# Two-layer transformer stack with sparse, block and differential attention plus feed-forward layers

A Trainium2 kernel in Tile, and a series of changes to it. Each change is traced through the code, then its result is given.

Class `K` keeps the residual `x` in SBUF and runs feed-forward, `mixer` and `hybrid` attention stages on it, with the weights and activations of its projections split into F32R high and low parts for the matmuls. PSUM is shared by four tags, `acc` (4 banks), `S` (2), `T` (1) and `O` (1), which together take its 8 banks. In `mixer` and `hybrid` a `Fill` object holds projection and output items as generators; `fill.us`, `fill.until` and `fill.all` issue their matmuls before, between and after the attention steps `scores`, `weigh`, `turn` and `values` that `pipeline` calls per slot. Inside `tc.manual_schedule(engines=MANUAL)` the four compute engines take their instructions in the order the code writes them, and Tile adds the semaphores and gives out the slots. `to_residual` sets its last `held` chunks aside in `tail` and runs them in `end`, which `out_end()` calls after `fill.all()`.

## The inputs

The reference program's inputs, by name, type and shape:

~~~text
x: float32 [1, 256, 1024]
norm_ffn1: float32 [2, 1024]
w_ffn1_gate: float32 [2, 1024, 2816]
w_ffn1_up: float32 [2, 1024, 2816]
w_ffn1_down: float32 [2, 2816, 1024]
norm_mix: float32 [2, 1024]
w_in: float32 [2, 1024, 2840]
pos_ck: float32 [2, 32, 64]
w_ck1: float32 [2, 2048, 256]
w_ck2: float32 [2, 256, 64]
pos_cv: float32 [2, 32, 64]
w_cv1: float32 [2, 2048, 256]
w_cv2: float32 [2, 256, 64]
w_out: float32 [2, 1024, 1024]
norm_ffn2: float32 [2, 1024]
w_ffn2_gate: float32 [2, 1024, 2816]
w_ffn2_up: float32 [2, 1024, 2816]
w_ffn2_down: float32 [2, 2816, 1024]
norm_final: float32 [1024]
positions_2: int32 [1, 256]
attn_norm_2: float32 [2, 1024]
w_in_2: float32 [2, 1024, 5444]
gate_bias_2: float32 [2, 2048]
a_q_norm_2: float32 [2, 64]
a_k_norm_2: float32 [2, 64]
idx_k_norm_2: float32 [2, 64]
b_q_norm_2: float32 [2, 64]
b_k_norm_2: float32 [2, 64]
diff_lambda_2: float32 [2, 4, 64]
b_subln_2: float32 [2, 128]
w_up_a_2: float32 [2, 512, 1024]
w_up_b_2: float32 [2, 512, 1024]
w_out_2: float32 [2, 1024, 1024]
ffn_norm_2: float32 [2, 1024]
w_ffn_in_2: float32 [2, 1024, 5632]
w_ffn_out_2: float32 [2, 2816, 1024]
~~~

## The kernel

This version passes the check below. Parts that the changes do not touch are left out, as marked.

~~~python
import math
from contextlib import ExitStack, nullcontext
import concourse.bass as bass
import concourse.tile as tile
from concourse import mybir
from concourse._compat import with_exitstack
from concourse.masks import make_identity
F32 = mybir.dt.float32
F32R = mybir.dt.float32r
BF16 = mybir.dt.bfloat16
I32 = mybir.dt.int32
AF = mybir.ActivationFunctionType
ALU = mybir.AluOpType
AX = mybir.AxisListType
ENG = mybir.EngineType
MANUAL = {ENG.PE, ENG.Activation, ENG.DVE, ENG.Pool}
PSUM = bass.MemoryType.PSUM
DEPTH = 2
S = 256
D = 1024
KT = 8
FF = 2816
NF = FF // 128
EPS = 1e-6
NEG = -1e30
MARK = -3e30
GC = math.sqrt(2.0 / math.pi)
LAM_INIT = [0.8 - 0.6 * math.exp(-0.3 * l) for l in range(DEPTH)]
TWO_PI_PARTS = (6.28125, 0.0019340515136718750, 1.2554228305816650e-06, 6.9531186e-10)
class K:
    def __init__(self, ctx, tc, a, out, n_stage=99, first=0):
        self.ctx, self.tc, self.nc = ctx, tc, tc.nc
        self.a, self.out = a, out
        self.n_stage, self.first = n_stage, first
    def pools(self):
        ctx, tc = self.ctx, self.tc
        self.cp = ctx.enter_context(tc.tile_pool(name="cp", bufs=1))
        self.xp = ctx.enter_context(tc.tile_pool(name="xp", bufs=1))
        self.wp = ctx.enter_context(tc.tile_pool(name="wp", bufs=4))
        self.sp = ctx.enter_context(tc.tile_pool(name="sp", bufs=2))
        self.pp = ctx.enter_context(tc.tile_pool(name="pp", bufs=1, space=PSUM))
    def acc(self, shape=None):
        t = self.pp.tile([128, 512], F32, tag="acc", name="acc", bufs=4)
        return t
    def psS(self):
        return self.pp.tile([128, 512], F32, tag="S", name="psS", bufs=2)
    def psT(self):
        return self.pp.tile([128, 512], F32, tag="T", name="psT", bufs=1)
    def psO(self):
        return self.pp.tile([128, 512], F32, tag="O", name="psO", bufs=1)
    def small(self, n, tag):
        return self.sp.tile([128, n], F32, tag=tag, name=tag, bufs=2)
    def first_consts(self):
        nc, a, cp = self.nc, self.a, self.cp
        self.ident = cp.tile([128, 128], F32, name="ident")
        make_identity(nc, self.ident)
        self.neghalf = cp.tile([128, 16], F32, name="neghalf")
        nc.gpsimd.memset(self.neghalf, -0.5)
        one = self.op.tile([128, 2], F32, name="one")
        nc.gpsimd.memset(one, 1.0)
        nc.gpsimd.tensor_tensor(one, one, self.neghalf[:, 0:2], op=ALU.pow)
        self.x = self.xp.tile([128, 2, D], F32, name="x")
        self.rows = self.op.tile([64, 128], F32, name="rows")
        rows0 = self.op.tile([16, 128], F32, name="rows0")
# ... lines 65 to 68 left out
        self.gcol = cp.tile([128, 5, DEPTH, KT], F32, name="gcol")
# ... lines 70 to 74 left out
    def loads(self):
# ... lines 76 to 79 left out
        rows2 = self.rows2 = self.op.tile([106, 128], F32, name="rows2")
# ... lines 81 to 85 left out
        self.rope1 = cp.tile([128, 2, 2, 16], F32, name="rope1")
        ld(self.rope1, a["rope1"])
        self.pi = self.op.tile([2, 128], I32, name="pi")
        ld(self.pi, a["positions_2"].rearrange("b (t p) -> (b t) p", t=2))
        self.fr = self.op.tile([128, 32], F32, name="fr")
        ld(self.fr, a["freq2"].partition_broadcast(128))
        self.gains2 = cp.tile([128, 5, DEPTH, 64], F32, name="gains2")
        for i, n in enumerate(("a_q_norm_2", "a_k_norm_2", "idx_k_norm_2", "b_q_norm_2", "b_k_norm_2")):
            ld(self.gains2[:, i], a[n].rearrange("l d -> (l d)").partition_broadcast(128))
        self.dl = self.op.tile([128, DEPTH, 4, 64], F32, name="dl")
# ... lines 96 to 99 left out
    def more_consts(self):
        nc, a, cp = self.nc, self.a, self.cp
        self.identb = cp.tile([128, 128], BF16, name="identb")
        nc.vector.tensor_copy(self.identb, self.ident)
        self.caus = cp.tile([128, 256], BF16, name="caus")
# ... lines 105 to 109 left out
        self.hbias = cp.tile([128, DEPTH, 16], F32, name="hbias")
        self.subln = cp.tile([128, DEPTH], F32, name="subln")
        self.posT = cp.tile([128, 2, DEPTH, 16], F32, name="posT")
        self.gfin = cp.tile([128, KT], F32, name="gfin")
# ... lines 114 to 128 left out
        self.cmask = cp.tile([128, 2, 16], F32, name="cmask")
        self.cvalid = cp.tile([128, 2, 16], F32, name="cvalid")
# ... lines 131 to 137 left out
        self.sel = cp.tile([128, 2, 32], F32, name="sel")
        idv = self.ident.rearrange("p (a b) -> p a b", a=2)
        nc.vector.tensor_tensor(self.sel, idv[:, :, 0:32], idv[:, :, 32:64], op=ALU.add)
    def wraw(self, src, shape, pieces=1):
        t = self.wp.tile([128] + shape, F32, tag="raw", name="raw", bufs=3)
# ... lines 143 to 151 left out
    def weights(self, src, shape, pieces=1):
        nc = self.nc
        with self.tc.high_priority(self.ahead) if self.ahead else nullcontext():
            raw = self.wraw(src, shape, pieces)
            hi = self.wp.tile([128] + shape, F32R, tag="hi", name="hi", bufs=4)
            lo = self.wp.tile([128] + shape, F32R, tag="lo", name="lo", bufs=4)
# ... lines 158 to 180 left out
    def behind(self, ins):
# ... lines 182 to 184 left out
        return es
    def split(self, hi, lo, src):
        nc = self.nc
        nc.scalar.activation(hi, src, AF.Copy)
        nc.vector.tensor_tensor(lo, src, hi.bitcast(F32), op=ALU.subtract)
# ... lines 190 to 192 left out
    def to_residual(self, yh, yl, w, nk, scale, after, held=2, fill=False):
# ... lines 194 to 217 left out
        tail = []
        def end():
            for t, n in after.order:
                for c, hl in tail:
                    for _ in part(c, hl, t, (n,)):
                        pass
                xs = self.x[:, t, n * 512 : (n + 1) * 512]
                nc.vector.scalar_tensor_tensor(xs, accs[t, n], scale, xs, op0=ALU.mult, op1=ALU.add)
                after(t, n)
        def run(c, hl):
            if c < nch - held:
                for t in range(2):
                    yield from part(c, hl, t, (0, 1))
            else:
                tail.append((c, hl))
# ... lines 233 to 240 left out
    def ffn(self, pr, wg, wu, wd, scale, after, start=None, load=None, extra=None):
# ... lines 242 to 244 left out
        with tc.tile_pool(name="ffn", bufs=2) as fp:
            gh = fp.tile([128, NF, S], F32R, name="gh", bufs=1)
            gl = fp.tile([128, NF, S], F32R, name="gl", bufs=1)
            def product(w, c, n, banks, first):
                cs = slice(c * 512, c * 512 + n * 128)
                for h in range(2):
# ... lines 251 to 267 left out
            def total(bank, name):
                low = fp.tile([128, S], F32, tag="low", name="low")
                nc.scalar.copy(low, bank[:, S : 2 * S])
                v = fp.tile([128, S], F32, tag=name, name=name, bufs=5)
                nc.vector.tensor_tensor(v, bank[:, 0:S], low, op=ALU.add)
                return v
            for c in range((NF + 3) // 4):
# ... lines 275 to 283 left out
                for j in range(n):
                    g = total(banks[j], "g")
                    nc.gpsimd.tensor_tensor(g, g, pr.rbc, op=ALU.mult)
                    th = fp.tile([128, S], F32, name="th")
# ... lines 288 to 292 left out
                for j in range(n):
# ... lines 294 to 296 left out
                    hh = fp.tile([128, S], F32, name="hh")
# ... lines 298 to 309 left out
        def run(hl):
            ps = [self.acc() for t in range(2)]
            for h in range(2):
                for t in range(2):
                    ts_ = slice(t * 128, (t + 1) * 128)
                    for j in range(4):
                        k = 4 * h + j
                        self.mm3(
                            ps[t][:, 0:n], pr.xh[:, k, ts_], pr.xl[:, k, ts_], hl[h][0][:, j, :], hl[h][1][:, j, :],
                            start=k == 0, stop=k == KT - 1,
                        )
                        yield 3 * (n / 2400 + 0.013)
            done(ps)
        return name, chunks, 16, run, None
    def proj(self, w, c0, n, xh, xl):
# ... lines 325 to 339 left out
        return ps
    def heads_T(self, dst, src, t, bank, scale=None):
        nc = self.nc
        ps = bank()
        for r in range(4):
            nc.tensor.transpose(ps[:, r * 128 : (r + 1) * 128], src[:, t, r * 128 : (r + 1) * 128], self.ident)
        o = dst[:, :, t * 128 : (t + 1) * 128]
        pv = ps.rearrange("p (r q) -> p r q", r=4)
        if t == 0:
            nc.scalar.activation(o, pv, AF.Copy, scale=1.0 if scale is None else scale)
        else:
            nc.vector.tensor_scalar(o, pv, 1.0 if scale is None else scale, None, op0=ALU.mult)
    def scores_exp(self, pool, qk, mask):
        nc = self.nc
        p = pool.tile([128, 2, 384], F32, tag="P", name="P", bufs=2)
        nm = pool.tile([128, 4], F32, name="nm", bufs=4)
        sm = pool.tile([128, 4], F32, name="sm", bufs=4)
# ... lines 357 to 374 left out
    def p_T(self, pool, p, n, k1):
        nc = self.nc
        k0 = self.psT()
        pt = pool.tile([128, n, 384], F32, tag="PT", name="PT", bufs=2)
        for i in range(n):
            nc.tensor.transpose(k0[:, 256 * i : 256 * i + 128], p[:, i, 256:384], self.ident)
            nc.tensor.transpose(k0[:, 256 * i + 128 : 256 * i + 256], p[:, i, 0:128], self.ident)
        nc.scalar.copy(pt[:, :, 0:256], k0[:, 0 : 256 * n].rearrange("p (i q) -> p i q", i=n))
        def rest(k1):
            for i in range(n):
                nc.tensor.transpose(k1[:, 128 * i : 128 * i + 128], p[:, i, 128:256], self.ident)
            nc.vector.tensor_copy(pt[:, :, 256:384], k1[:, 0 : 128 * n].rearrange("p (i q) -> p i q", i=n))
        if k1 is None:
            return pt, lambda: rest(self.psT())
        rest(k1)
        return pt, None
    def attend(self, pool, qk, vs, mask, coef, bank, end, start=True, stop=True):
        nc = self.nc
        st = {}
        def scores():
            st["p"] = self.scores_exp(pool, qk(), mask)
        def weigh():
            p, sm = st["p"]
            c = coef(sm)
            for i in range(2):
                nc.vector.tensor_scalar(p[:, i, 0:256], p[:, i, 0:256], c[:, i : i + 1], None, op0=ALU.mult)
            nc.vector.tensor_tensor(
                p[:, :, 256:384], p[:, :, 256:384], c[:, 2:4, None].to_broadcast([128, 2, 128]), op=ALU.mult
            )
        def turn():
            st["o"] = bank()
            st["pt"], rest = self.p_T(pool, st["p"][0], 2, st["o"][:, 256:512] if start else None)
            return rest
        def values():
            o, pt, v = st["o"], st["pt"], vs()
            oo = [o[64 * i : 64 * i + 64, 0:256] for i in range(2)]
            for i in range(2):
                nc.tensor.matmul(oo[i], v[i][0], pt[:, i, 0:256], start=start, stop=False)
            for i in range(2):
                nc.tensor.matmul(oo[i][:, 128:256], v[i][1], pt[:, i, 256:384], start=False, stop=stop)
            end(o)
        return scores, weigh, turn, values
    def pipeline(self, fill, slots, post, f1, f2, f3):
        for n in range(2):
            slots[n][0]()
            fill.tick(0.85)
            fill.us(2.2)
            slots[n][1]()
        fill.us(0.6)
        for n, (_, _, turn, values) in enumerate(slots):
            rest = turn()
            fill.tick(0.45 if rest else 0.65)
            fill.us(f1)
            if rest:
                rest()
                fill.tick(0.2)
                fill.us(0.9)
            values()
            fill.tick(0.65)
            if n in post:
                post[n]()
                fill.tick(0.45)
            if n + 2 < len(slots):
                slots[n + 2][0]()
                fill.tick(0.85)
            fill.us(f2 - 0.4 if rest else f2)
            if n + 2 < len(slots):
                slots[n + 2][1]()
            fill.us(f3 - 0.5 if rest else f3)
    def rope_part(self, pool, dst, src, h):
        nc = self.nc
        t1 = pool.tile([128, 2, h, 16], F32, tag="r1", name="r1")
        t2 = pool.tile([128, 2, h, 16], F32, tag="r2", name="r2")
        cos = self.rope1[:, :, 0, None, :]
        sin = self.rope1[:, :, 1, None, :]
        nc.gpsimd.tensor_tensor(t1, src[:, :, :, 0:16], cos.to_broadcast([128, 2, h, 16]), op=ALU.mult)
        nc.gpsimd.tensor_tensor(
            t2[:, :, :, 0:8], src[:, :, :, 8:16], sin[:, :, :, 0:8].to_broadcast([128, 2, h, 8]), op=ALU.mult
        )
        nc.gpsimd.tensor_tensor(
            t2[:, :, :, 8:16], src[:, :, :, 0:8], sin[:, :, :, 8:16].to_broadcast([128, 2, h, 8]), op=ALU.mult
        )
        nc.gpsimd.tensor_tensor(dst[:, :, :, 0:16], t1, t2, op=ALU.add)
    def mixer(self, l, pr, after):
# ... lines 459 to 461 left out
        with tc.tile_pool(name="mix", bufs=1) as mp, ExitStack() as es:
            def evac(ps, dst, n, c0=0):
                for t in range(2):
                    if t == 0:
                        nc.scalar.activation(dst[:, t, :], ps[t][:, c0 : c0 + n], AF.Copy, scale=rstd[:, t : t + 1])
                    else:
                        nc.vector.tensor_scalar(
                            dst[:, t, :], ps[t][:, c0 : c0 + n], rstd[:, t : t + 1], None, op0=ALU.mult
                        )
            oh = mp.tile([128, 8, S], F32R, name="oh")
            ol = mp.tile([128, 8, S], F32R, name="ol")
            kcb = mp.tile([128, 32], F32, name="kcb")
            vcb = mp.tile([128, 2, 128], F32, name="vcb")
# ... lines 475 to 479 left out
            kv = mp.tile([128, 2, 512], F32, name="kv")
            evac(ps, kv, 512)
            kw = mp.tile([128, 2, 280], F32, name="kw")
            gt = mp.tile([128, 2, 24], F32, name="gt")
            gr = mp.tile([128, 2, 24], F32, name="gr")
            cp = es.enter_context(tc.tile_pool(name="cmp", bufs=1))
# ... lines 486 to 489 left out
            def windows(ps):
# ... lines 491 to 495 left out
                rope2(kw[:, :, 0:128])
            def rope2(src):
                s4 = src.rearrange("p t (g d) -> p t g d", g=2)
                self.rope_part(mp, s4, s4, 2)
            def queries(ps):
                q = tok["q"] = mp.tile([128, 2, 512], F32, tag="tok", name="q", bufs=3)
# ... lines 502 to 506 left out
            def moba_in(name, rope):
                def done(ps):
                    m = tok[name] = mp.tile([128, 2, 512], F32, tag="tok", name=name, bufs=3)
# ... lines 510 to 514 left out
            def keys():
                for src in (kv[:, :, 256:384], kw[:, :, 0:128]):
                    pst = self.psT()
                    for t in range(2):
                        nc.tensor.transpose(pst[:, t * 128 : (t + 1) * 128], src[:, t, :], self.ident)
                    kt = mp.tile([128, S], F32, name="kt", tag="kt", bufs=2)
                    nc.vector.tensor_copy(kt, pst[:, 0:256])
                    kT.append(kt)
                    yield
# ... lines 524 to 531 left out
            def plain(sm):
                c = mp.tile([128, 4], F32, name="c", bufs=4)
# ... lines 534 to 536 left out
            def nsa(r, i):
                v, c0 = ((kv, 384), (kw, 128))[i - 1]
                gs = [slice(64 * g, 64 * g + 64) for g in range(2)]
                def bank():
                    if i == 1:
                        tok["o"] = self.psO()
                    return tok["o"]
                def end(o):
                    if i == 2:
                        nc.tensor.matmul(
                            o[:, 0:256], vcb[:, r % 2, :], tok["pcT"][:, r // 2, :], start=False, stop=True,
                        )
                        self.split(oh[:, r, :], ol[:, r, :], o[:, 0:256])
                return self.attend(
                    mp, lambda: [(qrT[h, r, :], kT[i - 1][h, :]) for h in gs],
                    lambda: [[v[:, t, c0 + 64 * g : c0 + 64 * g + 64] for t in range(2)] for g in range(2)],
                    self.caus, gated(r, i), bank, end, start=i == 1, stop=False,
                )
            def moba(k):
                return self.attend(
                    mp, lambda: [(mq[64 * j : 64 * j + 64, k, :], mk[64 * j : 64 * j + 64, k, :]) for j in range(2)],
                    lambda: [
                        [tok["mv"][:, t, (2 * k + j) * 64 : (2 * k + j) * 64 + 64] for t in range(2)] for j in range(2)
                    ],
                    self.caus, plain, self.psO,
                    lambda o: self.split(oh[:, 4 + k, :], ol[:, 4 + k, :], o[:, 0:256]),
                )
            w_out = a["w_out"][l]
# ... lines 565 to 575 left out
            fill = Fill([
                self.proj_item("kw", w_in, 1024, 280, pr, windows),
                self.proj_item("q", w_in, 0, 512, pr, queries),
                self.proj_item("mq", w_in, 1304, 512, pr, moba_in("mq", True)),
                self.proj_item("mk", w_in, 1816, 512, pr, moba_in("mk", True)),
                self.proj_item("mv", w_in, 2328, 512, pr, moba_in("mv", False)),
            ] + out)
            fill.prime()
            es.enter_context(tc.manual_schedule(engines=MANUAL))
            rope2(kv[:, :, 256:384])
            next(blocks)
            fill.us(2.5)
            next(blocks)
            fill.until("kw")
            next(blocks, None)
            next(comp)
            fill.us(4.5)
            next(comp)
            fill.until("q")
            kt_ = keys()
            fill.us(0.7)
            next(kt_)
            fill.us(0.7)
            next(kt_)
            qT, qrT, mq, mk = (mp.tile([128, 4, S], F32, tag="T4", name=n, bufs=4) for n in ("qT", "qrT", "mqT", "mkT"))
            fill.us(0.7)
            q = tok["q"]
            self.heads_T(qT, q, 0, self.psT, 0.125)
# ... lines 604 to 613 left out
            self.heads_T(qrT, q, 0, self.psT, 0.125)
            self.heads_T(qrT, q, 1, self.psO, 0.125)
            fill.us(1.0)
            probs = self.cmp_probs(mp, cp, qT, kcb, gt, tok)
            next(probs)
            fill.us(1.2)
            next(probs)
            slots = [nsa(r, i) for r in range(4) for i in (1, 2)] + [moba(k) for k in range(4)]
            post = {
                0: lambda: next(probs, None),
                2: lambda: self.heads_T(mq, tok["mq"], 0, self.psT, 0.125),
                3: lambda: self.heads_T(mq, tok["mq"], 1, self.psT, 0.125),
                4: lambda: self.heads_T(mk, tok["mk"], 0, self.psT),
                5: lambda: self.heads_T(mk, tok["mk"], 1, self.psT),
            }
            self.pipeline(fill, slots, post, 1.3, 1.1, 0.8)
            fill.all()
            es.close()
            out_end()
    def cmp_blocks(self, mp, l, kv, flats):
        nc = self.nc
        kds = []
        for i in range(2):
            kd = mp.tile([128, 2, 2, 2, 64], F32, tag="c2", name="kd", bufs=2)
            for t in range(2):
                nc.vector.tensor_copy(
                    kd[:, t],
                    kv[:, t, 128 * i : 128 * i + 128].rearrange("p (b d) -> p b d", b=2)[:, :, None, :]
                    .to_broadcast([128, 2, 2, 64]),
                )
            kds.append(kd)
        for i, kd in enumerate(kds):
            yield
            ps = self.psS()
            pv = ps.rearrange("p (g t) -> p g t", g=2)
            for g in range(2):
                for t in range(2):
                    nc.tensor.transpose(
                        pv[:, g, t * 128 : (t + 1) * 128], kd[:, t, g].rearrange("p u d -> p (u d)"),
                        self.ident,
                    )
            k2 = mp.tile([128, 2, S], F32, tag="k2", name="k2")
            nc.vector.tensor_copy(k2[0:64], pv[0:64])
            nc.scalar.copy(k2[64:128, :, 0:255], pv[64:128, :, 1:256])
            fl = mp.tile([128, 16, 2, 16], F32, name="fl", bufs=2)
            nc.gpsimd.memset(fl, 0.0)
            for g in range(2):
# ... lines 661 to 665 left out
                )
            flats.append(fl)
    def compress(self, mp, l, flats, kcb, vcb):
        nc, a = self.nc, self.a
        w2 = []
        for n in ("w_ck2", "w_cv2"):
            w = mp.tile([128, 2, 64], F32, name="w2", bufs=2)
            nc.gpsimd.dma_start(w, a[n][l].rearrange("(m p) d -> p m d", p=128))
            w2.append(w)
        def fetch(h):
            return [
                self.wraw(a[n][l][h * 1024 : (h + 1) * 1024, :].rearrange("(j p) f -> p j f", p=128), [8, 256])
                for n in ("w_ck1", "w_cv1")
            ]
        ws = fetch(0)
        yield
        ps = self.psS()
        for h in range(2):
            for j in range(0, 8, 2):
                for i, w in enumerate(ws):
                    for u in range(2):
                        gq = 32 * (2 * i + u)
# ... lines 688 to 696 left out
        hs = mp.tile([128, 256], F32, tag="hs", name="hs")
        nc.vector.tensor_copy(hs, ps[:, 0:256])
        yield
        ps = self.psS()
        for m in range(2):
            nc.tensor.matmul(
                ps[:, m * 64 : (m + 1) * 64], hs[:, m * 128 : (m + 1) * 128],
                self.sel.rearrange("p a b -> p (a b)"), start=True, stop=True,
            )
        z = mp.tile([128, 128], F32, name="z")
        u = mp.tile([128, 128], F32, name="u")
        nc.vector.tensor_copy(z, ps[:, 0:128])
        nc.vector.tensor_tensor(u, z, z, op=ALU.mult)
        nc.vector.tensor_scalar(u, u, 0.044715, 1.0, op0=ALU.mult, op1=ALU.add)
# ... lines 711 to 723 left out
            gs = slice(64 * g, 64 * g + 64)
            nc.vector.tensor_scalar(kcb[gs, 16 * g : 16 * g + 16], ps[gs, 0:16], 0.5, None, op0=ALU.mult)
        ps = self.psS()
        zr = mp.tile([128, 2, 2, 2, 32], F32, tag="c2", name="zr", bufs=2)
        nc.gpsimd.memset(zr, 0.0)
        for m in range(2):
            nc.vector.tensor_copy(
                zr[:, m, :, :, 0:16],
                zz[:, m, 1, :].rearrange("p (g n) -> p g n", g=2)[:, None, :, :].to_broadcast([128, 2, 2, 16]),
            )
        for m in range(2):
            nc.tensor.matmul(
                ps[:, 0:64], zr[:, m].rearrange("p u g n -> p (u g n)"), w2[1][:, m, :],
                start=m == 0, stop=m == 1,
            )
# ... lines 739 to 744 left out
    def cmp_probs(self, mp, cp, qT, kcb, gt, tok):
# ... lines 746 to 753 left out
        e = cp.tile([128, 2, 8, 16], F32, tag="hs", name="e")
# ... lines 755 to 759 left out
        m = mp.tile([128, 16], F32, name="em")
# ... lines 761 to 767 left out
        c = mp.tile([128, 16], F32, name="ec")
        nc.vector.tensor_reduce(c, ev, axis=AX.X, op=ALU.add)
        nc.vector.tensor_scalar(c, c, 1.0, None, op0=ALU.max)
        nc.vector.reciprocal(c, c)
        c4 = c.rearrange("p (t r g) -> p t r g", t=2, r=4)
        g5 = gt.rearrange("p t (g r i) -> p t r g i", g=2, r=4)
        pc = cp.tile([128, 2, 8, 32], F32, tag="c2", name="pc", bufs=2)
        nc.gpsimd.memset(pc, 0.0)
        for t in range(2):
            nc.vector.tensor_tensor(c4[:, t], c4[:, t], g5[:, t, :, :, 0], op=ALU.mult)
            nc.vector.tensor_tensor(
                pc[:, t, :, 0:16], e[:, t], c[:, 8 * t : 8 * t + 8, None].to_broadcast([128, 8, 16]), op=ALU.mult,
            )
        yield
        ps = self.psT()
        pv = ps.rearrange("p (u q) -> p u q", u=2)
        for u in range(2):
# ... lines 785 to 789 left out
        pcT = cp.tile([128, 2, S], F32, tag="k2", name="pcT")
# ... lines 791 to 805 left out
    def angles(self):
        nc, cp, a = self.nc, self.cp, self.a
        self.cos2 = cp.tile([128, 2, 64], F32, name="cos2")
        self.sin2 = cp.tile([128, 2, 64], F32, name="sin2")
        self.nlam = cp.tile([128, DEPTH], F32, name="nlam")
        with self.tc.tile_pool(name="ang", bufs=1) as p:
            dv = self.dl.rearrange("p l (i u) d -> p (l i) u d", u=2)
            pr = p.tile([128, 4, 64], F32, name="pr")
            nc.vector.tensor_tensor(pr, dv[:, :, 0, :], dv[:, :, 1, :], op=ALU.mult)
            sm = p.tile([128, 4], F32, name="sm")
# ... lines 816 to 825 left out
            pf = p.tile([2, 128], F32, name="pf")
# ... lines 827 to 829 left out
            pos = p.tile([128, 2], F32, name="pos")
            nc.vector.tensor_copy(pos, ps[:, 0:2])
            r = p.tile([128, 2, 32], F32, name="r")
            for t in range(2):
                nc.vector.tensor_scalar(r[:, t], self.fr, pos[:, t : t + 1], None, op0=ALU.mult)
            n = p.tile([128, 2, 32], F32, name="n")
# ... lines 836 to 850 left out
    def rope_full(self, pool, x, h, cos, sin, rstd=None, eng=None, out=None):
# ... lines 852 to 854 left out
        t1 = pool.tile([128, h, 64], F32, tag="ra", name="t1", bufs=2)
        t2 = pool.tile([128, h, 64], F32, tag="rb", name="t2", bufs=1)
# ... lines 857 to 873 left out
    def hybrid(self, l, pr, after):
# ... lines 875 to 877 left out
        with tc.tile_pool(name="hyb", bufs=1) as mp, ExitStack() as es:
            self.scratch = lambda: mp.tile([128, D], F32, tag="T4b", name="gfull", bufs=2)
            def tables(i):
                tab = mp.tile([128, 2, 2, 64], F32, name="tab", bufs=2)
# ... lines 882 to 892 left out
            def evac(ps, n, tag, bufs=1):
                dst = mp.tile([128, 2, n], F32, tag=tag, name=tag, bufs=bufs)
                for t in range(2):
                    nc.scalar.activation(dst[:, t, :], ps[t][:, 0:n], AF.Copy, scale=rms["r"][:, t : t + 1])
                return dst
            def heads(name, i):
                def done(ps):
                    rstd = rms["r"]
                    ms = mp.tile([128, 2, 8], F32, name="ms", tag="ms", bufs=2)
                    dst = mp.tile([128, 2, 512], F32, tag="tok", name=name, bufs=4)
                    for t in range(2):
                        q = mp.tile([128, 8, 64], F32, tag="sq", name="sq")
# ... lines 905 to 923 left out
            def values(name):
                def done(ps):
                    tok[name] = evac(ps, 512, "tok", 4)
                return done
# ... lines 928 to 930 left out
            pr.finish()
            rms["r"] = pr.rstd
            ix = evac(ps, 324, "ix")
            pr.broadcast()
            ikd = mp.tile([128, 2, 2, 64], F32, name="ikd")
            iks = mp.tile([128, 2, 64], F32, tag="sq", name="iks")
            ims = mp.tile([128, 2], F32, name="ims")
# ... lines 938 to 940 left out
            def index_rope(t):
                for f in self.rope_full(
                    mp, ix[:, t, 0:256].rearrange("p (h d) -> p h d", h=4), 4, self.cos2[:, t], self.sin2[:, t],
                    eng=nc.vector,
                ) + self.rope_full(
                    mp, ix[:, t, 256:320].rearrange("p (h d) -> p h d", h=1), 1,
                    tab[:, 0, t], tab[:, 1, t], lambda: ir[:, t : t + 1], eng=nc.vector, out=ikd[:, t],
                ):
                    f()
            iT = mp.tile([128, 4, S], F32, tag="mb", name="iT", bufs=2)
            iqT, ikT = iT[:, 0:2, :], iT[:, 2, :]
            def index_T():
                ps = self.psS()
                pv = ps.rearrange("p (r q) -> p r q", r=2)
                ps2 = self.psS()
                for t in range(2):
                    for r in range(2):
                        nc.tensor.transpose(
                            pv[:, r, t * 128 : (t + 1) * 128], ix[:, t, r * 128 : (r + 1) * 128], self.ident
                        )
                    nc.tensor.transpose(
                        ps2[:, t * 128 : (t + 1) * 128], ikd[:, t].rearrange("p u d -> p (u d)"), self.ident
                    )
                nc.scalar.copy(iqT, pv)
                nc.vector.tensor_copy(ikT, ps2[:, 0:256])
            iw = mp.tile([128, 2, 4], F32, name="iw")
            nc.vector.tensor_scalar(iw, ix[:, :, 320:324], 0.5 * 0.125, None, op0=ALU.mult)
            sc = mp.tile([128, 384], F32, name="sc")
            sm = mp.tile([128, 384], BF16, name="selm")
            def index_scores():
                for t, o0, n in ((1, 0, 256), (0, 256, 128)):
                    o = sc[:, o0 : o0 + n]
                    for r in range(2):
                        ps = [self.psS() for _ in range(2)]
                        for j in range(2):
                            hs = slice(64 * j, 64 * j + 64)
                            nc.tensor.matmul(
                                ps[j][:, 0:n], iqT[hs, r, t * 128 : (t + 1) * 128], ikT[hs, 0:n], start=True, stop=True
                            )
                        for j in range(2):
                            h = 2 * r + j
                            if h == 0:
                                nc.vector.tensor_scalar(
                                    o, ps[j][:, 0:n], 0.0, iw[:, t, 0:1], op0=ALU.max, op1=ALU.mult
                                )
                            else:
                                rl = mp.tile([128, 256], F32, name="rl", bufs=2)
                                nc.scalar.activation(rl[:, 0:n], ps[j][:, 0:n], AF.Relu)
                                nc.vector.scalar_tensor_tensor(
                                    o, rl[:, 0:n], iw[:, t, h : h + 1], o, op0=ALU.mult, op1=ALU.add
                                )
                        yield
            def index_top(gap):
                tasks = []
                for o0, n in ((0, 256), (256, 128)):
                    o = sc[:, o0 : o0 + n]
                    so = sm[:, o0 : o0 + n]
                    def first(dg=o[:, n - 128 : n]):
                        nc.gpsimd.affine_select(
                            out=dg, in_=dg, compare_op=ALU.is_ge, fill=NEG, base=0,
                            pattern=[[-1, 128]], channel_multiplier=1,
                        )
                    def eight(o=o):
                        m8 = mp.tile([128, 8], F32, name="m8", bufs=2)
# ... lines 1005 to 1015 left out
            yah = mp.tile([128, 4, S], F32R, name="yah")
            yal = mp.tile([128, 4, S], F32R, name="yal")
            def plain(sm_):
                c = mp.tile([128, 4], F32, name="c", bufs=4)
                nc.vector.reciprocal(c, sm_)
                return c
            ma = mp.tile([128, 8, S], F32, name="ma")
# ... lines 1023 to 1028 left out
                def run(hl):
                    ps = [self.acc() for j in range(2)]
                    for h in range(2):
                        hi, lo = hl[h]
                        for j in range(4):
                            fs = slice(j * 128, (j + 1) * 128)
                            for k in range(4):
                                self.mm3(
                                    ps[j // 2][:, (j % 2) * S : (j % 2 + 1) * S], hi[:, k, fs], lo[:, k, fs],
                                    xh[:, 4 * h + k, :], xl[:, 4 * h + k, :],
                                    start=h == 0 and j % 2 == 0 and k == 0, stop=h == 1 and j % 2 == 1 and k == 3,
                                )
                                yield 0.36
                    d = dst()
                    for j in range(2):
                        z = d[:, 2 * j : 2 * j + 2, :]
                        nc.vector.tensor_tensor(
                            z, ps[j].rearrange("p (f s) -> p f s", f=2),
                            pr.rbc[:, None, :].to_broadcast([128, 2, S]), op=ALU.mult,
                        )
                        for u in range(2):
                            f = 8 * i + 4 * c + 2 * j + u
                            nc.scalar.activation(
                                z[:, u, :], z[:, u, :], AF.Tanh, scale=0.5, bias=self.hbias[:, l, f : f + 1]
                            )
# ... lines 1054 to 1056 left out
                def run(hl):
                    hi, lo = hl[0]
                    for j in range(2):
                        ps = self.acc()
                        for u in range(2):
                            fs = slice((2 * j + u) * 128, (2 * j + u + 1) * 128)
                            for k in range(4):
                                self.mm3(
                                    ps[:, u * S : (u + 1) * S], hi[:, k, fs], lo[:, k, fs], yh()[:, k, :], yl()[:, k, :],
                                    start=u == 0 and k == 0, stop=u == 1 and k == 3,
                                )
                                yield 0.36
                        done(4 * c + 2 * j, ps.rearrange("p (f s) -> p f s", f=2))
# ... lines 1070 to 1079 left out
            yss = mp.tile([128, 8], F32, name="yss")
            def diff(h):
# ... lines 1082 to 1085 left out
                def weigh():
# ... lines 1087 to 1089 left out
                    nc.vector.tensor_scalar(cv[:, :, 1], cv[:, :, 1], self.nlam[:, l : l + 1], None, op0=ALU.mult)
                    for r, (c0, c1) in enumerate(((0, 256), (256, 384))):
                        p0, p1 = p[:, 0, c0:c1], p[:, 1, c0:c1]
                        nc.vector.tensor_scalar(p0, p0, c[:, 2 * r : 2 * r + 1], None, op0=ALU.mult)
                        nc.vector.scalar_tensor_tensor(
                            p0, p1, c[:, 2 * r + 1 : 2 * r + 2], p0, op0=ALU.mult, op1=ALU.add
                        )
                def turn():
                    st["o"] = self.psO()
                    st["pt"] = self.p_T(mp, st["p"][0], 1, st["o"][:, 256:512])[0][:, 0, :]
                def vals():
                    o, pt = st["o"], st["pt"]
                    vh = [tok["bv"][:, t, h * 128 : (h + 1) * 128] for t in range(2)]
                    nc.tensor.matmul(o[:, 0:128], pt[:, 0:128], vh[0], start=True, stop=True)
                    nc.tensor.matmul(o[:, 128:256], pt[:, 128:256], vh[0], start=True, stop=False)
                    nc.tensor.matmul(o[:, 128:256], pt[:, 256:384], vh[1], start=False, stop=True)
                    if h == 0:
                        tok["yb"] = mp.tile([128, 2, 512], F32, tag="tok", name="yb", bufs=4)
                    for t in range(2):
                        yo = tok["yb"][:, t, h * 128 : (h + 1) * 128]
                        nc.vector.tensor_copy(yo, o[:, t * 128 : (t + 1) * 128])
                        junk = self.sp.tile([128, 128], BF16, tag="junk2", name="junk2", bufs=1)
                        nc.scalar.activation(
                            junk, o[:, t * 128 : (t + 1) * 128], AF.Square,
                            accum_out=yss[:, 4 * t + h : 4 * t + h + 1],
                        )
                return scores, weigh, turn, vals
            def norm_y():
                yr = self.rstd_of(yss, 128, "h")
                for n in ("ybh", "ybl"):
                    tok[n] = mp.tile([128, 4, S], F32R, tag="T4b", name=n, bufs=2)
# ... lines 1121 to 1140 left out
            def gate_b(c):
                gb[c] = mp.tile([128, 4, S], F32, tag="mb", name="mb", bufs=2)
# ... lines 1143 to 1147 left out
            def up_a(f, ps):
                if f % 4 == 0:
                    mh.append(mp.tile([128, 4, S], F32R, tag="tok", name="mh", bufs=4))
                    ml.append(mp.tile([128, 4, S], F32R, tag="tok", name="ml", bufs=4))
                m, g = ma[:, f : f + 2, :], gb[f // 4][:, f % 4 : f % 4 + 2, :]
                nc.vector.scalar_tensor_tensor(m, m, 1.0, ps, op0=ALU.add, op1=ALU.mult)
                nc.gpsimd.tensor_tensor(m, m, g, op=ALU.add)
                fs = slice(f % 4, f % 4 + 2)
                self.split(mh[f // 4][:, fs, :], ml[f // 4][:, fs, :], m)
            out, out_end = self.to_residual(
                lambda k: mh[k // 4][:, k % 4, :], lambda k: ml[k // 4][:, k % 4, :], a["w_out_2"][l], KT,
                0.5, after, held=1, fill=True,
            )
# ... lines 1161 to 1177 left out
            aqT, akT = (mp.tile([128, 4, S], F32, tag="T4a", name=n, bufs=2) for n in ("aqT", "akT"))
            bqT, bkT = (mp.tile([128, 4, S], F32, tag="T4b", name=n, bufs=2) for n in ("bqT", "bkT"))
            fill.prime()
            es.enter_context(tc.manual_schedule(engines=MANUAL))
            fill.later(2.5, lambda: index_rope(0))
            fill.later(6.0, lambda: index_rope(1))
            fill.until("xb")
            index_T()
            fill.tick(0.65)
            fill.us(2.0)
            for _ in index_scores():
                fill.tick(0.35)
                fill.us(1.6)
            index_top(1.5)
            fill.until("xc")
            fill.us(1.0)
            self.heads_T(bqT, tok["xb"], 0, self.psT, 0.125)
            self.heads_T(bqT, tok["xb"], 1, self.psO, 0.125)
            fill.until("g00")
            fill.us(2.0)
            self.heads_T(bkT, tok["xc"], 0, self.psT)
            self.heads_T(bkT, tok["xc"], 1, self.psO)
            fill.until("xk")
            fill.us(1.0)
            self.heads_T(aqT, tok["xa"], 0, self.psT, 0.125)
            self.heads_T(aqT, tok["xa"], 1, self.psO, 0.125)
            fill.until("bv")
            fill.us(0.5)
            self.heads_T(akT, tok["xk"], 0, self.psT)
            self.heads_T(akT, tok["xk"], 1, self.psO)
            slots = [diff(h) for h in range(4)] + [sparse(k) for k in range(4)]
            self.pipeline(fill, slots, {3: norm_y}, 1.3, 1.3, 1.3)
            fill.us(2.0)
            for t in range(2):
                y_T(t)
                fill.tick(0.45)
                fill.us(1.2)
            fill.all()
            es.close()
            out_end()
    def run(self):
# ... lines 1219 to 1221 left out
        self.op = once.enter_context(self.tc.tile_pool(name="once", bufs=1))
# ... lines 1223 to 1285 left out
class Prep:
    def __init__(self, k, gain, fin):
        self.k, self.gain, self.fin = k, gain, fin
        self.xx = k.xp.tile([128, KT, 2, S], F32R, tag="xx", name="xx")
        self.xh, self.xl = self.xx[:, :, 0, :], self.xx[:, :, 1, :]
        self.sq = k.small(4, "sq")
# ... lines 1292 to 1313 left out
    def square(self, t, n):
        k = self.k
        junk = k.sp.tile([128, 512], BF16, tag="junk", name="junk", bufs=1)
# ... lines 1317 to 1329 left out
    def finish(self):
        k, nc = self.k, self.k.nc
        if self.fin:
            k.final_norm(self)
        else:
            self.rstd = self.rms()
    def broadcast(self):
# ... lines 1337 to 1344 left out
        self.rbc = k.sp.tile([128, S], F32, tag="rbc", name="rbc", bufs=1)
        nc.vector.tensor_copy(self.rbc, ps[:, 0:S])
class Chunk:
    def __init__(self, k, src, shape):
        self.k, self.src, self.shape, self.raw = k, src, shape, None
    def ask(self):
        if self.raw is None:
            self.raw = self.k.wraw(self.src, self.shape)
    def half(self, h):
        k, nc = self.k, self.k.nc
        if h == 0:
            self.hi = k.wp.tile([128] + self.shape, F32R, tag="hi", name="hi", bufs=4)
            self.lo = k.wp.tile([128] + self.shape, F32R, tag="lo", name="lo", bufs=4)
# ... lines 1358 to 1361 left out
class Fill:
    def __init__(self, items):
        self.items = list(items)
        self.halves = [(c, h) for it in self.items for c in it[1] for h in range(2)]
        self.upto = [0]
        for it in self.items:
            self.upto.append(self.upto[-1] + 2 * len(it[1]))
        self.pos, self.now, self.debt = 0, 0.0, 0.0
        self.i, self.gen, self.n, self.past, self.tasks = 0, None, 0, set(), []
    def split(self, upto):
        while self.pos < min(upto, len(self.halves)):
            for c, _ in self.halves[self.pos : self.pos + 6]:
                c.ask()
            c, h = self.halves[self.pos]
            c.half(h)
            self.pos += 1
    def prime(self):
        self.split(self.upto[1])
    def later(self, t, fn):
        self.tasks.append((self.now + t, len(self.tasks), fn))
    def tick(self, t):
        self.now += t
        while True:
            due = sorted(x for x in self.tasks if x[0] <= self.now and x[2] is not None)
            if not due:
                return
            self.tasks[due[0][1]] = (due[0][0], due[0][1], None)
            due[0][2]()
    def step(self):
# ... lines 1391 to 1410 left out
        return True
    def us(self, t):
        self.debt += t
        while self.debt > 0 and self.step():
            pass
    def until(self, name):
        while name not in self.past:
            self.step()
        self.debt = 0.0
    def all(self):
        while self.step():
            pass
        self.tick(1e9)
@with_exitstack
def block_kernel(ctx: ExitStack, tc: tile.TileContext, a, out, n_stage=99, first=0):
    K(ctx, tc, a, out, n_stage, first).run()
_INS = [
    "x", "norm_ffn1", "w_ffn1_gate", "w_ffn1_up", "w_ffn1_down", "norm_mix", "w_in", "pos_ck", "w_ck1",
    "w_ck2", "pos_cv", "w_cv1", "w_cv2", "w_out", "norm_ffn2", "w_ffn2_gate", "w_ffn2_up", "w_ffn2_down",
    "norm_final", "positions_2", "attn_norm_2", "w_in_2", "gate_bias_2", "a_q_norm_2", "a_k_norm_2",
    "idx_k_norm_2", "b_q_norm_2", "b_k_norm_2", "diff_lambda_2", "b_subln_2", "w_up_a_2", "w_up_b_2",
    "w_out_2", "ffn_norm_2", "w_ffn_in_2", "w_ffn_out_2",
]
_OUTS = [((1, 256, 1024), "float32")]
# ... lines 1435 to 1444 left out
def kernel(**inputs):
# ... lines 1446 to 1454 left out
    for name, v in data.items():
        v = _np.ascontiguousarray(v)
        arrays[f"in_{name}_dram"] = v
        args[name] = nc.dram_tensor(
# ... lines 1459 to 1461 left out
    out = nc.dram_tensor("out_0_dram", shape, _mybir.dt.from_np(_np.dtype(dtype)), kind="ExternalOutput").ap()
# ... lines 1463 to 1467 left out
~~~

## The check

Each version is built for the chip and then run in the instruction-level simulator with its race detector on. The run must end, and the outputs must be finite and agree with the reference within bounds. A version can fail by a data race (a PSUM bank conflict among them), a semaphore race, a deadlock, NaN or inf, wrong values, a read of memory that it has not written, or a refusal by the build. The simulator fills memory that was never written with NaN and refuses most reads of bytes that still belong to an earlier tile. Tile gives a tile its slot at its first write; tiles of one tag take their slots in the order in which the code first writes them, while other ready work may be reordered; a deadlock over slots is found when the kernel is built.

## Change 1, to the kernel above

~~~diff
--- before.py
+++ after.py
@@ -1198,7 +1198,7 @@
             self.heads_T(bkT, tok["xc"], 0, self.psT)
             self.heads_T(bkT, tok["xc"], 1, self.psO)
             fill.until("xk")
-            fill.us(1.0)
+            fill.us(6.0)
             self.heads_T(aqT, tok["xa"], 0, self.psT, 0.125)
             self.heads_T(aqT, tok["xa"], 1, self.psO, 0.125)
             fill.until("bv")
~~~

The change lengthens, from 1.0 to 6.0, the filler work that `hybrid` issues between `fill.until("xk")` and the transposes into `aqT`. Two things are to be checked: whether every `tok` tile first written in the longer fill finds a slot whose earlier tile has had its last read issued, and whether `fill.until("bv")` and the later `acc` users still proceed when more items are already past.

A 512-column projection item yields 16 times, each `3 * (n / 2400 + 0.013)`, which is 0.679, so it costs 10.9. A gate item yields 0.36 for 2 x 4 x 4 = 32 steps, 11.5. The shorter up items, 16 x 0.36, consume attention outputs that `pipeline` makes later. `until` ends with `self.debt = 0.0`, so `fill.us(6.0)` covers nine projection steps or seventeen gate steps. A `tok` tile of a projection item is first written in `done`, behind the item's last step, and `yb` is first written in `pipeline`. No item finishes inside the longer fill, so no `tok` tile needs a slot there.

The item left half done holds two `acc` banks of four. The eight transposes into `aqT` use `self.psT` and `self.psO`, which are other tags, and read `tok["xa"]`, whose item is already past. `bv` is itself a 512-column projection, so 6.0 cannot complete it. `fill.until("bv")` steps on to its end and sets the debt to zero again, leaving `Fill` at the same item and step as with 1.0. Every later request for `acc`, `raw`, `hi` and `lo` keeps its order.

Verdict: it passes the check.

Result: the version passed the check.

## Change 2, to the kernel above

~~~diff
--- before.py
+++ after.py
@@ -1153,7 +1153,7 @@
                 nc.vector.scalar_tensor_tensor(m, m, 1.0, ps, op0=ALU.add, op1=ALU.mult)
                 nc.gpsimd.tensor_tensor(m, m, g, op=ALU.add)
                 fs = slice(f % 4, f % 4 + 2)
-                self.split(mh[f // 4][:, fs, :], ml[f // 4][:, fs, :], m)
+                fill.later(2.0, lambda: self.split(mh[f // 4][:, fs, :], ml[f // 4][:, fs, :], m))
             out, out_end = self.to_residual(
                 lambda k: mh[k // 4][:, k % 4, :], lambda k: ml[k // 4][:, k % 4, :], a["w_out_2"][l], KT,
                 0.5, after, held=1, fill=True,
~~~

The change defers the `split` of `m` into `mh` and `ml` in `up_a` through `fill.later` with a delay of 2.0. Two things are to be checked: whether every deferred `split` is issued before the first `to_residual` matmul that reads its part of `mh` and `ml`, and whether the delayed first writes of `mh` and `ml` leave the order of `tok` slots satisfiable.

Between two `up_a` calls an up item yields 0.36 for two `u` and four `k`, 2.88 in all. `step` drives the clock: `index_T` reads `ikd`, which the `index_rope` tasks due at 2.5 and 6.0 write, directly after `fill.until("xb")` with no `tick` call between. A split due after 2.0 is therefore issued before the next of the calls f = 0, 2, 4, 6. Only f = 6 is still open when the output chunks start. Its columns are k = 6 and 7, the last of `KT`; `held=1` puts the last chunk into `tail`, which `end` runs in `out_end()`, after `fill.all()` has closed with `self.tick(1e9)`. Each lambda holds its own call's `f`, `fs` and `m`, and `m` is a slice of `ma` belonging to that `f` alone.

`tok` has four slots, and its last four tiles are the two `mh` and two `ml`. `tick` takes tasks sorted by due time, so their first writes keep the order f = 0, then f = 4, high before low. A later first write only finds more reads of the earlier tiles already issued.

Verdict: it passes the check.

Result: the version passed the check.

## Change 3, to the kernel above

~~~diff
--- before.py
+++ after.py
@@ -424,11 +424,13 @@
         for n, (_, _, turn, values) in enumerate(slots):
             rest = turn()
             fill.tick(0.45 if rest else 0.65)
-            fill.us(f1)
             if rest:
+                fill.us(1.4)
                 rest()
                 fill.tick(0.2)
-                fill.us(0.9)
+            if n + 1 < len(slots):
+                slots[n + 1][1]()
+            fill.us(1.0 if rest else f1)
             values()
             fill.tick(0.65)
             if n in post:
@@ -438,9 +440,6 @@
                 slots[n + 2][0]()
                 fill.tick(0.85)
             fill.us(f2 - 0.4 if rest else f2)
-            if n + 2 < len(slots):
-                slots[n + 2][1]()
-            fill.us(f3 - 0.5 if rest else f3)
     def rope_part(self, pool, dst, src, h):
         nc = self.nc
         t1 = pool.tile([128, 2, h, 16], F32, tag="r1", name="r1")
@@ -547,12 +546,16 @@
                             o[:, 0:256], vcb[:, r % 2, :], tok["pcT"][:, r // 2, :], start=False, stop=True,
                         )
                         self.split(oh[:, r, :], ol[:, r, :], o[:, 0:256])
+                        tok["n"] = r + 1
                 return self.attend(
                     mp, lambda: [(qrT[h, r, :], kT[i - 1][h, :]) for h in gs],
                     lambda: [[v[:, t, c0 + 64 * g : c0 + 64 * g + 64] for t in range(2)] for g in range(2)],
                     self.caus, gated(r, i), bank, end, start=i == 1, stop=False,
                 )
             def moba(k):
+                def end(o):
+                    self.split(oh[:, 4 + k, :], ol[:, 4 + k, :], o[:, 0:256])
+                    tok["n"] = 5 + k
                 return self.attend(
                     mp, lambda: [(mq[64 * j : 64 * j + 64, k, :], mk[64 * j : 64 * j + 64, k, :]) for j in range(2)],
                     lambda: [
~~~

The change moves the `weigh` call for the next slot ahead of `values` in `pipeline`, drops the later call and the `f3` fill, and adds `tok["n"]` counts and an `end` in `moba`. Two things are to be checked: whether `weigh` runs exactly once for each slot before its `turn`, and whether `moba` still fills `oh` and `ol` and any reader of `tok["n"]` gets the right count.

The opening loop `for n in range(2):` still ends with `slots[n][1]()`, so slots 0 and 1 are both weighed before the main loop starts. In the main loop, `slots[n + 1][1]()` at n = 0 is slot 1 again. At n = 1 it is slot 2, whose scores were issued at the end of n = 0, and so on. The counts are one for slot 0, two for slot 1 and one for each later slot.

`weigh` works in place: `p[:, i, 0:256]` is multiplied by `c[:, i : i + 1]`, and `p[:, :, 256:384]` by `c[:, 2:4, None]`. The second call applies c once more, so `nsa(0, 2)` reaches `p_T` scaled by c squared. Its product accumulates in the bank that `end` splits into `oh[:, 0, :]`, and `w_out` carries it into `x`. In `hybrid`, slot 1 is `diff(1)`, which also rewrites `p0` in place.

In `moba` the call to `attend` still passes `lambda o: self.split(...)`; the new `end` is not passed, so indices 4 to 7 are filled. Nothing is misordered, but slot 1 carries wrong weights into the output.

Verdict: it gives wrong values.

Result: the version gave wrong values.

~~~text
output 0 (1, 256, 1024): relative error 6.315e-01 (under 2e-2 is asked for); farthest at (0, 199, 756): 18.17783546447754 for -14.20047378540039
~~~
